# A change to a kernel

A Trainium2 kernel in Tile. Each change is traced through the code before it is run; then its result is given, and at the end why.

## The inputs

From the reference program:

~~~python
D_MODEL = 1024
BATCH = 1
SEQ = 512
DEPTH = 1
N_HEADS = 8
N_KV_HEADS = 2
HEAD_DIM = 64
GQA_GROUP = N_HEADS // N_KV_HEADS
ATTN_DIM = N_HEADS * HEAD_DIM
KV_DIM = N_KV_HEADS * HEAD_DIM
WINDOW = 128
ATTN_BLOCK = 128
ROT_DIM = HEAD_DIM // 4
ROPE_THETA = 500000.0
CONV_DIM = D_MODEL // 2
CONV_WIDTH = 3
SPLIT_SIZES = (ATTN_DIM, KV_DIM, KV_DIM, CONV_DIM, CONV_DIM, CONV_DIM, D_MODEL, D_MODEL)
PROJ_WIDTH = sum(SPLIT_SIZES)
SPLIT_POINTS = tuple(int(v) for v in np.cumsum(SPLIT_SIZES)[:-1])
N_GROUPS = 4
EXPERTS_PER_GROUP = 8
N_EXPERTS = N_GROUPS * EXPERTS_PER_GROUP
TOP_K = 2
D_FF_EXPERT = D_MODEL // 4
MOE_BLOCK = 128
NORM_EPS = 1e-6
MASK_VALUE = -1e30
DEPTH_2 = 2
GRID_W = 64
Q_BLOCK = 128
ROPE_THETA_2 = 10000.0
EPS = 1e-6
A_HEADS = 8
A_KV_HEADS = 2
B_HEADS = 8
B_Q_RANK = 384
B_KV_RANK = 256
B_NOPE = 64
B_ROPE = 32
B_V = 64
C_HEADS = 16
C_WIN_ROWS = 8
C_WIN_COLS = 16
D_FF = 4 * D_MODEL
A_Q = A_HEADS * HEAD_DIM
A_KV = A_KV_HEADS * HEAD_DIM
def setup_inputs(seed=0):
    out = dict(first_inputs(seed))
    for name, value in second_inputs(seed + 1).items():
        if name != "x":
            out[name + "_2"] = value
    return out
def setup_inputs(seed=0):
    import zlib
    import numpy as np
    out = dict(_drawn_inputs(seed))
    spreads = {}
    factors = {'q_norm_g': 7.567,
     'k_norm_g': 8.0,
     'attn_sink': 8.0,
     'b_router_group': 7.907,
     'b_router_expert': 5.142,
     'norm_mix_2': 4.155,
     'ev_a_q_norm_2': 8.0,
     'ev_a_k_norm_2': 8.0,
     'ev_b_q_norm_2': 8.0,
     'ev_b_kv_norm_2': 8.0,
     'od_rpb_2': 7.115}
    for name, (base, spread) in spreads.items():
        noise = np.random.default_rng([zlib.crc32(name.encode()), seed]).standard_normal(out[name].shape)
        drawn = base * np.exp(spread * noise) if base else spread * noise
        out[name] = __import__('jax').numpy.asarray(drawn.astype(out[name].dtype))
    for name, factor in factors.items():
        out[name] = (out[name] * factor).astype(out[name].dtype)
    return out
~~~

## The kernel

This version passes the check below. Parts that the changes do not touch are left out, as marked.

~~~python
from contextlib import ExitStack
import numpy as np
import concourse.bass as bass
import concourse.tile as tile
from concourse import mybir
F32 = mybir.dt.float32
F32R = mybir.dt.float32r
BF = mybir.dt.bfloat16
I32 = mybir.dt.int32
AF = mybir.ActivationFunctionType
OP = mybir.AluOpType
AX = mybir.AxisListType
T = 512
D = 1024
NB = 8
EPS = 1e-6
NEG = -1e30
NRAW = 3
NSPL = 4
SPL = 512
class Core:
    def __init__(self, ctx, tc, aps):
        self.tc, self.nc, self.a = tc, tc.nc, aps
        self.ctx = ctx
        self.const = ctx.enter_context(tc.tile_pool(name="const", bufs=1))
        self.slab = ctx.enter_context(tc.tile_pool(name="slab", bufs=1))
        self.wp = ctx.enter_context(tc.tile_pool(name="wp", bufs=1))
        self.tmp = ctx.enter_context(tc.tile_pool(name="tmp", bufs=1))
        self.ps = ctx.enter_context(tc.tile_pool(name="ps", bufs=1, space=bass.MemoryType.PSUM))
        self.dram = ctx.enter_context(tc.tile_pool(name="dr", bufs=1, space=bass.MemoryType.DRAM))
# ... lines 31 to 37 stand in the diff
        self.side = []
        self.due = []
        self.ratio = 1.0
        self.raw = {}
        self.spl = {}
    def add_job(self, ap, blocks, split=True, ring=0):
        j = len(self.jobs)
        self.jobs.append((ap, ring))
        gs, off = [], 0
        for w, n in blocks:
            if not split:
                gs.append((off, w * n, w))
                off += w * n
                continue
            while n:
                k = min(n, SPL // w)
                gs.append((off, w * k, w))
                off += w * k
                n -= k
        for i, (o, n, w) in enumerate(gs):
            self.groups.append((j, o, n, w, split, i == len(gs) - 1))
    def _dma(self):
        while self.n_dma < len(self.jobs):
            ap, ring = self.jobs[self.n_dma]
# ... lines 62 to 71 stand in the diff
        del self.raw[j]
        self.rings[self.jobs[j][1]][2] -= 1
        self._dma()
    def _split(self, upto):
        nc = self.nc
        while self.n_split < len(self.groups) and self.n_split <= upto:
            j, off, n, w, split, last = self.groups[self.n_split]
            if not split or j not in self.raw:
                break
            r = self.raw[j][:, off:off + n]
            h = self.wp.tile([128, SPL], F32R, name="wh", tag="wh", bufs=NSPL)
            l = self.wp.tile([128, SPL], F32R, name="wl", tag="wl", bufs=NSPL)
            nc.scalar.copy(h[:, :n], r)
# ... lines 85 to 89 left out
    def blk_w(self, ahead=NSPL - 1):
        g = self.cur
        j, off, n, w, split, last = self.groups[g]
# ... lines 93 to 102 left out
    def take_raw(self):
        j = self.groups[self.cur][0]
        self.cur += 1
        self.n_split = self.cur
        self._dma()
        return j, self.raw[j]
    def mark(self, label):
        pass
    def pool(self, es, name, side="left"):
        return es.enter_context(self.tc.tile_pool(name=name, bufs=1, side=side, reuse_waits="tile"))
    def bank(self, tag="acc"):
        bufs = {"acc": 2, "S": 3, "T": 2, "O": 1}[tag]
        return self.ps.tile([128, 512], F32, name="ps" + tag, tag=tag, bufs=bufs)
    def t512(self, dt=F32, tag="t", bufs=7, pool=None):
        return (pool or self.tmp).tile([128, 512], dt, name=tag, tag=tag, bufs=bufs)
    def run(self, main):
        n = 0.0
        for _ in main:
# ... lines 121 to 129 left out
    def later(self, n, f):
        self.due.append([n, f])
# ... lines 132 to 143 left out
    def mm3(self, acc, wh, wl, xh, xl, first, last):
        nc = self.nc
        nc.tensor.matmul(acc, wh, xh, start=first, stop=False)
        nc.tensor.matmul(acc, wh, xl, start=False, stop=False)
        nc.tensor.matmul(acc, wl, xh, start=False, stop=last)
    def block(self, nk, xh, xl, acc, first=True, last=True, x0=0):
        for k in range(nk):
            wh, wl = self.blk_w()
            self.mm3(acc[:wh.shape[1]], wh, wl, xh[:, x0 + k], xl[:, x0 + k],
                     first and k == 0, last and k == nk - 1)
            yield
    def split(self, src, h, l, scale=None):
        nc = self.nc
        if scale is None:
            nc.scalar.copy(h, src)
            nc.vector.tensor_sub(l, src, h)
        else:
            nc.scalar.activation(h, src, AF.Copy, scale=scale)
            nc.vector.scalar_tensor_tensor(l, src, scale, h, op0=OP.mult, op1=OP.subtract)
# ... lines 163 to 168 left out
        for _ in range(3):
# ... lines 170 to 173 left out
    def few(self, shape, dt=F32):
# ... lines 175 to 180 left out
    def norm_tokens(self, s, n=D):
        t = self.bank("T")
        self.token_sums(s, self.ones[:, 0:1], 1, t, 0)
        a = self.few((4,))
        self.nc.vector.tensor_scalar(a, t[:, :4], 1.0 / n, EPS, op0=OP.mult, op1=OP.add)
        r = self.tmp.tile([128, 4], F32, name="rcol", tag="rcol", bufs=3)
        self.nc.vector.tensor_copy(r, self.rsqrt(a, (4,)))
        return r
# ... lines 189 to 192 left out
    def row_tile(self, cols):
        out = self.tmp.tile([128, T], F32, name="rstd", tag="rstd", bufs=1)
        t = self.bank("T")
        self.rows(cols, t)
        self.nc.scalar.copy(out, t)
        return out
    def norm_begin(self, g0):
        H = self.slab.tile([128, NB, T], F32R, name="xh", tag="H")
        L = self.slab.tile([128, NB, T], F32R, name="xl", tag="L")
        s = self.tmp.tile([128, T], F32, name="ss", tag="ss", bufs=1)
        def done(d, xd):
            self.split(xd, H[:, d], L[:, d], self.gains[:, g0 + d:g0 + d + 1])
            self.square(s, xd, d)
        return H, L, s, done
    def square(self, s, x, d):
        if d == 0:
            self.nc.scalar.activation(s, x, AF.Square)
        else:
            q = self.t512()
            self.nc.scalar.activation(q, x, AF.Square)
            self.nc.gpsimd.tensor_add(s, s, q)
GAINS = dict(norm1=0, norm2=8, mix0=16, mix1=24, ffn0=32, ffn1=40, final=48, q=56, k=57, aq=58, ak=59,
             bq=60, bkv=63, convw=65, convb=77, sink=81)
NGAIN = 89
def setup(c):
    nc, a = c.nc, c.a
    c.gains = c.const.tile([128, NGAIN], F32, name="gains")
# ... lines 220 to 222 left out
    c.ident, c.ones, c.blk = cst[:, 0:128], cst[:, 128:256], cst[:, 256:384]
# ... lines 224 to 228 left out
def ffn(c, X, H, L, s, finish):
    nc = c.nc
    c.mark("ffn")
    with c.tc.tile_pool(name="ffn", bufs=1, reuse_waits="tile") as pool:
        us = {}
        st = {}
        def evac(acc, uh, ul):
            r = c.t512()
            r2 = c.t512()
            u = c.t512()
            nc.scalar.activation(r, acc, AF.Relu)
            nc.gpsimd.tensor_mul(r2, r, st["r2"])
# ... lines 241 to 248 left out
            st["r2"] = c.row_tile(st["q"])
# ... lines 250 to 262 left out
        def down(ch):
            uh, ul = us.pop(ch)
            for d in range(NB):
                acc = c.bank()
                yield from c.block(FC, uh, ul, acc)
                nc.vector.tensor_add(X[:, d], acc, X[:, d])
                if ch == 7:
                    finish(d)
# ... lines 271 to 278 left out
def final_norm(c, X, s, out):
    nc = c.nc
    c.mark("final")
    rstd = c.row_tile(c.norm_tokens(s))
    g0 = GAINS["final"]
# ... lines 284 to 296 left out
def lay_ffn(up, down):
    u = blocks(up, 32, 8).transpose(2, 1, 0, 3).reshape(32, 128, 1024)
    dn = blocks(down, 8, 32)
    jobs = []
# ... lines 301 to 311 left out
class Heads:
    def __init__(self, c, n, cos, sin, mask):
        self.c, self.n, self.cos, self.sin, self.mask = c, n, cos, sin, mask
        self.bank = c.bank("O")
    def take(self, acc, g, b, write):
# ... lines 317 to 319 left out
        nc.scalar.activation(z, acc, AF.Copy, scale=g)
# ... lines 321 to 323 left out
        def turn():
            t1 = c.t512()
            t2 = c.t512()
            nc.vector.stream_shuffle(t2, z, self.mask)
            nc.gpsimd.tensor_mul(t1, z, self.cos)
            nc.gpsimd.tensor_mul(t2, t2, self.sin)
            c.later(5, lambda: add(t1, t2))
        def add(t1, t2):
# ... lines 332 to 335 left out
    def scales(self, rcol):
        c, nc = self.c, self.c.nc
        n = 2 * self.n
        r2 = c.few((4,))
# ... lines 340 to 355 left out
def v_tokens(c, acc, V, rcol):
# ... lines 357 to 359 left out
    def turn():
        t = c.bank("T")
        for i in range(4):
            nc.tensor.transpose(t[:, i * 128:i * 128 + 128], vz[:, i * 128:i * 128 + 128], c.ident)
        nc.vector.tensor_mul(V, t.rearrange("p (i f) -> p i f", f=128), rcol[:, :, None].to_broadcast([128, 4, 128]))
# ... lines 365 to 380 left out
def pairs_attn(c, units, scores, scale, pv, sink=None, lag=2, ready=None):
# ... lines 382 to 385 left out
    def s_step(n):
# ... lines 387 to 393 left out
        src, w = scores(u, hh, i, nm, p)
        nc.scalar.activation(p[:, :w], src, AF.Exp, bias=nm, scale=scale(u, hh, i), accum_out=d["sm"][:, i, hh:hh + 1])
        d["p"][hh, i] = p
    def t_step(n):
# ... lines 398 to 406 left out
        src = t[:, :128 * len(kbs)].rearrange("p (a b) -> p a b", b=128)
# ... lines 408 to 413 left out
    def f_step(u):
# ... lines 415 to 417 left out
            e = c.at.tile([128, 4, 2], F32, name="es", tag="es", bufs=2)
# ... lines 419 to 421 left out
        rs = c.at.tile([128, 4, 2], F32, name="rs", tag="rs", bufs=2)
# ... lines 423 to 429 left out
        rb = c.t512()
# ... lines 431 to 450 left out
def w_jobs(c):
# ... lines 452 to 456 left out
    for j in range(4):
        c.add_job(a["w_in_g"][j], [(128, 16)])
    for j in range(2):
        c.add_job(a["w_ap"][j], [(128, 16)])
    for j in range(4):
        c.add_job(a["w_out"][j], [(128, 16)])
WSWAP = list(range(8, 16)) + list(range(8)) + list(range(16, 32))
class WindowPV:
    def __init__(self, c, V, vcol, oh, ol, bufs):
        self.c, self.V, self.vcol, self.oh, self.ol, self.bufs = c, V, vcol, oh, ol, bufs
# ... lines 467 to 473 left out
    def run(self, u, pt, o):
        nc = self.c.nc
        for kb in range(4):
            q = self.kbs(kb)
            for hh in range(2):
                v = self.vcol(u, hh)
                nc.tensor.matmul(o[64 * hh:64 * hh + 64, q[0] * 128:q[-1] * 128 + 128],
                                 self.V[:, kb, v:v + 64],
                                 pt[:, hh, 3 * kb + q[0] - kb + 1:3 * kb + q[-1] - kb + 2, :],
                                 start=kb == 0, stop=kb == 3, skip_group_check=True)
            yield
    def out(self, u, o, rb):
        t = self.c.t512()
        self.c.nc.vector.tensor_mul(t, o, rb)
        self.c.split(t, self.oh[:, u], self.ol[:, u])
class FullPV(WindowPV):
    def kbs(self, i):
        return range(4)
    def alloc(self, u):
        return self.c.slab.tile([128, 2, 4, T], F32, name="pt", tag="X")
    def dst(self, pt, hh, i):
        return pt[:, hh, :, i * 128:i * 128 + 128]
    def run(self, u, pt, o):
        for kb in range(4):
            for hh in range(2):
                v = self.vcol(u, hh)
# ... lines 500 to 506 stand in the diff
    H, L, s, done = c.norm_begin(GAINS["norm1"])
    xin = c.slab.tile([128, NB, T], F32, name="xin", tag="X")
    for d in range(NB):
        nc.sync.dma_start(xin[:, d], a["xT"][:, d])
        if d == 3:
            c._dma()
    for d in range(NB):
        done(d, xin[:, d])
    es1, es2, es3 = ExitStack(), ExitStack(), ExitStack()
    pool2 = c.pool(es1, "win2", "right")
    qst = pool2.tile([128, 4, 2, T], F32R, name="qst")
    oh, ol = qst[:, :, 0], qst[:, :, 1]
    chl = pool2.tile([128, 8, T], F32R, name="chl", tag="sga")
    ch, cl = chl[:, :4], chl[:, 4:]
    mg = c.slab.tile([128, NB, T], F32, name="mg", tag="X")
# ... lines 522 to 532 left out
    nc.vector.tensor_scalar(nsink, G[:, GAINS["sink"]:GAINS["sink"] + 8], -1.0, None, op0=OP.mult)
    st = {}
    def scores(u, hh, i, nm, sm):
# ... lines 536 to 539 left out
        p = c.bank("S")
        for part in range(2):
            nc.tensor.matmul(p[:, :w], qst[:, u, hh, i * 128:i * 128 + 128],
                             kst[:, kv, part, lo * 128:hi * 128 + 128], start=part == 0, stop=part == 1)
        m0 = (lo - i + 1) * 128
        nc.vector.tensor_tensor_reduce(out=sm[:, :w], in0=p[:, :w], in1=wm[:, m0:m0 + w], scale=1.0,
                                       scalar=-3e38, op0=OP.add, op1=OP.max, accum_out=nm)
        nc.vector.tensor_scalar(nm, nm, st["nf"][:, i, h:h + 1], nsink[:, h:h + 1], op0=OP.mult, op1=OP.min)
# ... lines 548 to 554 left out
    def evac(acc, out=None):
        z = c.t512(tag="z2", bufs=4, pool=pool2) if out is None else out
        nc.vector.tensor_mul(z, acc, st["rstd"])
# ... lines 558 to 562 left out
        st["rstd"] = c.row_tile(st["rcol"])
# ... lines 564 to 574 left out
    def main():
# ... lines 576 to 588 left out
        for j in range(4):
            zs = []
            for m in range(3):
                acc = c.bank()
                yield from c.block(8, H, L, acc)
                zs.append(evac(acc))
                if m == 1:
                    u = c.t512()
                    cv = c.t512()
                    nc.gpsimd.tensor_mul(u, zs[0], zs[1])
                    cw = lambda t: G[:, GAINS["convw"] + 4 * t + j:GAINS["convw"] + 4 * t + j + 1]
                    nc.scalar.activation(cv, u, AF.Identity, bias=G[:, GAINS["convb"] + j:GAINS["convb"] + j + 1],
                                         scale=cw(1))
                    nc.vector.scalar_tensor_tensor(cv[:, 1:], u[:, :T - 1], cw(0), cv[:, 1:], op0=OP.mult, op1=OP.add)
                    nc.vector.scalar_tensor_tensor(cv[:, :T - 1], u[:, 1:], cw(2), cv[:, :T - 1], op0=OP.mult, op1=OP.add)
            co = c.t512()
            nc.gpsimd.tensor_mul(co, cv, zs[2])
            c.split(co, ch[:, j], cl[:, j])
        for d in range(NB):
            acc = c.bank()
            yield from c.block(8, H, L, acc)
            z = evac(acc)
            nc.scalar.activation(z, z, AF.Tanh, scale=0.5)
            acc = c.bank()
            yield from c.block(4, ch, cl, acc)
            nc.vector.scalar_tensor_tensor(mg[:, d], z, 1.0, acc, op0=OP.add, op1=OP.mult)
        for d in range(NB):
            acc = c.bank()
            yield from c.block(8, H, L, acc)
            if d == 0:
                st["sga"] = pool2.tile([128, 8, T], F32, name="sga", tag="sga")
            evac(acc, st["sga"][:, d])
            nc.scalar.activation(st["sga"][:, d], st["sga"][:, d], AF.Tanh, scale=0.5)
# ... lines 622 to 624 left out
    mh = pool3.tile([128, NB, T], F32R, name="mh")
    ml = pool3.tile([128, NB, T], F32R, name="ml")
    def main2():
        for d in range(NB):
            acc = c.bank()
            yield from c.block(4, oh, ol, acc)
            t = c.t512()
            t2 = c.t512()
            nc.vector.scalar_tensor_tensor(t, sga[:, d], 1.0, acc, op0=OP.add, op1=OP.mult)
            nc.gpsimd.tensor_add(t2.rearrange("p (c r) -> p r c", r=8), t.rearrange("p (r c) -> p r c", r=8),
                                 mg[:, d].rearrange("p (r c) -> p r c", r=8))
# ... lines 636 to 644 stand in the diff
    nc = c.nc
    nn = {}
    c.mark("out")
    def main():
        c.ratio = 0
        xr = {}
        for d in range(NB):
            for e in range(d, min(NB, d + 2)):
                if e not in xr:
                    xr[e] = c.t512(tag="xres", bufs=3, pool=c.xpool)
                    nc.gpsimd.dma_start(xr[e], res(e))
            acc = c.bank()
            yield from c.block(8, mh, ml, acc)
            if d == 0:
                nn["n"] = norm()
            nc.vector.tensor_add(X[:, d], acc, xr[d])
            nn["n"][3](d, X[:, d])
    c.run(main())
    return nn["n"][:3]
def l0_jobs(c):
    a = c.a
    for j in range(5):
        c.add_job(a["ev_a"][j], [(128, 16)])
    c.add_job(a["ev_b"], [(128, 8), (32, 8)])
    c.add_job(a["ev_ukv"], [(128, 8), (512, 2)])
    for j in range(2):
        c.add_job(a["ev_uq"][j], [(96, 12)])
    for j in range(4):
        c.add_job(a["ev_out"][j], [(128, 16)])
ASWAP = list(range(16, 32)) + list(range(16))
BSWAP = list(range(8, 16)) + list(range(8)) + list(range(24, 32)) + list(range(16, 24))
class Cat:
    def __init__(self, *tiles):
        self.blocks = [t[:, i] for t in tiles for i in range(t.shape[1])]
    def __getitem__(self, ix):
        return self.blocks[ix[1]]
def l0(c, nn, res, norm):
    nc, a, G = c.nc, c.a, c.gains
    H, L, s = nn
    c.mark("l0")
    es = ExitStack()
    pool2 = c.pool(es, "ev2")
# ... lines 687 to 701 left out
        for part in range(2):
            nc.tensor.matmul(t, qa[:, u, hh, i * 128:i * 128 + 128], kA[:, u // 2, part], start=part == 0, stop=part == 1)
        nc.vector.tensor_reduce(nm, t, axis=AX.X, op=OP.max)
# ... lines 705 to 717 left out
        nc.vector.tensor_reduce(nm, t, axis=AX.X, op=OP.max)
# ... lines 719 to 728 left out
    def latent(n, g0, dst, tag):
        ss = c.tmp.tile([128, T], F32, name="ss", tag="ss", bufs=1)
# ... lines 731 to 735 left out
        def scale():
            t = c.bank("T")
            c.token_sums(ss, c.ones[:, 0:1], 1, t, 0)
            r2 = c.few((4,))
            nc.vector.tensor_mul(r2, st["rcol"], st["rcol"])
# ... lines 741 to 744 left out
            nc.vector.tensor_mul(o, c.rsqrt(v, (4,)), st["rcol"])
# ... lines 746 to 751 left out
        st["rstd"] = c.row_tile(st["rcol"])
# ... lines 753 to 764 left out
    def main():
# ... lines 766 to 782 left out
        acc = c.bank()
        yield from c.block(8, H, L, acc)
        z = c.t512(tag="z", bufs=4, pool=pool)
        nc.vector.tensor_mul(z[64:96], acc[:32], st["rstd"][:32])
# ... lines 787 to 810 left out
        for i in range(4):
            acc = c.bank()
            for k in range(2):
                x = [ckv[:, part, k, i * 128:i * 128 + 128] for part in range(2)]
                wh, wl = w[k]
# ... lines 816 to 840 left out
    X = c.slab.tile([128, NB, T], F32, name="x", tag="X")
    nn = outproj(c, Cat(qa[:, :, 0], ob[:, :, 0]), Cat(qa[:, :, 1], ob[:, :, 1]), X, res, norm)
# ... lines 843 to 877 left out
def l1(c, nn, res, norm):
    nc, a, G = c.nc, c.a, c.gains
    H, L, s = nn
    c.mark("l1")
    es = ExitStack()
    pool2 = c.pool(es, "od2")
    oh = pool2.tile([128, 8, T], F32R, name="oh")
# ... lines 885 to 893 left out
    raw = {}
    bms = {}
    def load_bias(g):
        raw[g] = pool.tile([128, 8, 4, 48], F32, name="bias", tag="bias", bufs=2)
        for qr in range(8):
            src = bass.AP(tensor=rp.tensor, offset=rp.offset + (g * 15 + qr) * 256,
# ... lines 900 to 910 left out
    def scores(u, hh, i, nm, sm):
        if i == 0:
            bms[hh] = qk[u][2][hh]
        q, k, _ = qk[u]
# ... lines 915 to 917 left out
        for part in range(2):
# ... lines 919 to 925 left out
    def main():
        load_bias(0)
        for half in range(2):
            accs = [c.bank(t) for t in (("S", "S", "S", "acc"), ("acc", "T", "T", "O"))[half]]
            for k in range(8):
                wh, wl = c.blk_w()
# ... lines 932 to 939 left out
                    st["rstd"] = c.row_tile(st["rcol"])
            for i in range(4):
                nc.scalar.activation(V[:, i, half * 512:half * 512 + 512], accs[i], AF.Copy,
                                     scale=st["rcol"][:, i:i + 1])
# ... lines 944 to 947 left out
        for u in range(8):
# ... lines 949 to 952 left out
            yield from c.block(8, H, L, acc)
            z = c.t512(tag="z", bufs=2, pool=pool)
            nc.vector.scalar_tensor_tensor(z, acc, 0.125, st["rstd"], op0=OP.mult, op1=OP.mult)
# ... lines 956 to 958 left out
            yield from c.block(8, H, L, acc)
            while u >= 1 and c.started < u:
                yield
            z = c.t512(tag="z", bufs=2, pool=pool)
            nc.vector.tensor_mul(z, acc, st["rstd"])
# ... lines 964 to 969 left out
    c.xpool = c.pool(es, "odx")
    X = c.slab.tile([128, NB, T], F32, name="x", tag="X")
    nn = outproj(c, oh, ol, X, res, norm)
    es.close()
    return X, nn
def lay_l1(i):
    o = {}
    w = i["od_w_qkv_2"][0]
    v = w[:, 2048:].reshape(2, 4, 128, 2, 512)
    o["od_v"] = v.transpose(3, 0, 2, 1, 4).reshape(4, 128, 2048)
# ... lines 980 to 982 left out
    r[:, :, :, 16:47] = i["od_rpb_2"][0].reshape(4, 4, 15, 31).transpose(0, 2, 1, 3)[:, ::-1, :, ::-1]
    o["rpb"] = r
    return o
def l1_constants():
    qc = np.repeat(np.arange(16), 8)[:, None]
    out = []
    for i, k0, n in ((1, 0, 48), (0, 0, 32), (3, 32, 32)):
        c = 16 * i + qc
        cs = np.clip(c - 8, 0, 48)
        kc = np.repeat(np.arange(k0, k0 + n), 8)[None]
        out.append(np.where((kc >= cs) & (kc < cs + 16), 0, NEG).astype(np.float32))
    return {"odmask": np.concatenate(out, axis=1)}
# ... lines 995 to 1018 stand in the diff
        nc.gpsimd.tensor_copy(self.tri, self.mc[:, 512:640])
# ... lines 1020 to 1025 stand in the diff
        nc = self.c.nc
        v = self.small(name + "v", 4, n)
        nc.vector.tensor_tensor(v, src, mx[:, :, None].to_broadcast([128, 4, n]), op=OP.is_equal)
        nc.vector.tensor_mul(v, v, desc[:, None, :].to_broadcast([128, 4, n]))
        vm = self.small(name + "m", 4)
        nc.vector.tensor_reduce(vm, v, axis=AX.X, op=OP.max)
# ... lines 1032 to 1045 stand in the diff
        eg = self.small("eg", 4, 4)
        nc.vector.tensor_sub(eg, gl, gm[:, :, None].to_broadcast([128, 4, 4]))
        nc.scalar.activation(eg, eg, AF.Exp)
        og = self.first("og", gl, gm, self.d4, 4)
        sel = self.small("sel", 4, 32)
        ogx = og[:, :, :, None].to_broadcast([128, 4, 4, 8])
        nc.vector.tensor_mul(sel.rearrange("p b (g e) -> p b g e", e=8), el.rearrange("p b (g e) -> p b g e", e=8), ogx)
        ei = self.small("ei", 4, 8)
        nc.vector.tensor_reduce(ei, sel.rearrange("p b (g e) -> p b e g", e=8), axis=AX.X, op=OP.add)
        m1 = self.small("m1", 4)
        m2 = self.small("m2", 4)
        nc.vector.tensor_reduce(m1, ei, axis=AX.X, op=OP.max)
        o1 = self.first("o1", ei, m1, self.d8, 8)
        e2 = self.small("e2", 4, 8)
        nc.vector.scalar_tensor_tensor(e2, o1, -3e38, ei, op0=OP.mult, op1=OP.add)
        nc.vector.tensor_reduce(m2, e2, axis=AX.X, op=OP.max)
        o2 = self.first("o2", e2, m2, self.d8, 8)
        o12 = self.small("o12", 4, 8)
        nc.vector.tensor_add(o12, o1, o2)
        A = self.small("A", 4, 32)
        A4 = A.rearrange("p b (g e) -> p b g e", e=8)
        nc.vector.tensor_mul(A4, ogx, o12[:, :, None, :].to_broadcast([128, 4, 4, 8]))
        Ab = self.small("Ab", 4, 32, dt=BF)
# ... lines 1069 to 1076 left out
        dm = self.small("dm", 4)
        nc.vector.tensor_sub(dm, m2, m1)
        ex = self.small("ex", 4)
        nc.scalar.activation(ex, dm, AF.Exp)
        gs = self.small("gs", 4)
        nc.vector.tensor_reduce(gs, eg, axis=AX.X, op=OP.add)
        den = self.small("den", 4)
        nc.vector.tensor_scalar(den, ex, 1.0, None, op0=OP.add)
        nc.vector.tensor_mul(den, den, gs)
        g1 = self.small("g1", 4)
        g2 = self.small("g2", 4)
        nc.vector.reciprocal(g1, den)
        nc.vector.tensor_mul(g2, g1, ex)
        gv = self.small("gv", 4, 8)
        nc.vector.tensor_mul(gv, o1, g1[:, :, None].to_broadcast([128, 4, 8]))
        nc.vector.tensor_mul(o2, o2, g2[:, :, None].to_broadcast([128, 4, 8]))
        nc.vector.tensor_add(gv, gv, o2)
# ... lines 1094 to 1103 stand in the diff
        nc.vector.tensor_copy(G3[1], Gp)
        nc.vector.tensor_sub(Gp, Gp, G3[1])
        nc.vector.tensor_copy(G3[2], Gp)
        self.pos = self.small("pos", 4, 32)
        nc.vector.scalar_tensor_tensor(self.pos, pt[:, :128].rearrange("p (b e) -> p b e", e=32), 1.0, A,
                                       op0=OP.add, op1=OP.mult)
        nc.vector.tensor_scalar(self.pos, self.pos, -1.0, None, op0=OP.add)
        cm = self.small("cm", 1)
        nc.vector.tensor_reduce(cm, pt[:, 128:160], axis=AX.X, op=OP.max)
        self.most = self.small("most", 1, dt=I32)
        nc.vector.tensor_copy(self.most, cm)
# ... lines 1115 to 1136 stand in the diff
                                            in_offset=bass.IndirectOffsetOnAxis(ap=idg, axis=0))
        return xg
    def turn(self, xg):
        c, nc = self.c, self.c.nc
        xt = self.pool2.tile([128, 8, 128], F32, name="xt", tag="xt", bufs=2)
        for h in range(2):
# ... lines 1143 to 1175 stand in the diff
        c, nc = self.c, self.c.nc
        for half in range(2):
            acc = c.bank("O" if half else "acc")
            for f in range(2):
                for e in range(2):
                    o = f * 1024 + half * 512
                    nc.tensor.matmul(acc[64 * e:64 * e + 64], ht[:, f, 64 * e:64 * e + 64], ws[e][:, o:o + 512],
                                     start=f == 0, stop=f == 1, skip_group_check=True)
            sl = slice(half * 512, half * 512 + 512)
# ... lines 1185 to 1191 stand in the diff
        c, nc = self.c, self.c.nc
        acc = c.bank()
        n = 0
        for Y, C in slots:
            for y in Y:
                nc.tensor.matmul(acc, y[:, d * 128:d * 128 + 128], C, start=n == 0, stop=n == 2 * len(slots) - 1)
                n += 1
        nc.vector.tensor_add(X[:, d], acc, X[:, d])
    def beyond(self, X):
# ... lines 1201 to 1289 stand in the diff
            xt[p + 1] = m.turn(xg.pop(p + 1))
        q = (p // 2 - 1) * 2
        ds = list(range(4)) if p % 2 == 0 else list(range(4, 8))
        if q >= 0:
            comb(q, ds[0])
            comb(q, ds[1])
        ht = m.turn_hid(hd)
# ... lines 1297 to 1305 stand in the diff
        if d == 0:
            c.mark("lastcomb")
        comb(NP - 2, d)
        if d == 0:
            nn = c.norm_begin(next_g)
        nn[3](d, X[:, d])
        nc.gpsimd.dma_start(c.xdr[:, d], X[:, d])
    m.es.close()
    return nn[:3]
# ... lines 1315 to 1321 stand in the diff
    dn = i["w_down_e"][0].reshape(NP, 2, 2, 128, 1024).transpose(0, 1, 3, 2, 4).reshape(NP, 2, 128, 2048)
    o["e_w"] = np.concatenate([gu, dn], axis=1)
    return o
def moe_constants():
    m = np.zeros((128, 664), np.float32)
    p = np.arange(128)
    m[:, :512] = np.arange(512)
# ... lines 1329 to 1335 left out
def feat3(w):
    return np.concatenate([feat(r) for r in w], axis=1)
def perm(x):
    return x.reshape(x.shape[:-1] + (8, 64)).swapaxes(-1, -2).reshape(x.shape)
def mblocks(w, order, per):
    kb = w.shape[0] // 128
    b = w.reshape(kb, 128, -1, 128).transpose(2, 1, 0, 3)[order]
    n = len(order) // per
    return b.reshape(n, per, 128, kb * 128).transpose(0, 2, 1, 3).reshape(n, 128, per * kb * 128)
def lay_window(i):
# ... lines 1346 to 1348 left out
    o["w_gccp"] = np.concatenate([mblocks(w, list(range(26, 34)), 1),
                                  mblocks(i["w_conv_proj"][0], list(range(8)), 1)], axis=2)
# ... lines 1351 to 1353 left out
    xT = i["x"][0].T.reshape(8, 128, 512).transpose(1, 0, 2)
    o["xT"] = xT
    o["xP"] = perm(xT)
# ... lines 1357 to 1364 left out
    return np.concatenate(cols, axis=1)
def rope_consts(theta, dim, pos):
    inv = np.power(np.float64(np.float32(theta)), (-np.arange(0, dim, 2, dtype=np.float32) / np.float32(dim)).astype(np.float64))
    ang = (pos.astype(np.float32)[None, :] * inv.astype(np.float32)[:, None]).astype(np.float64)
    cos, sin = np.cos(ang), np.sin(ang)
    return np.concatenate([cos, cos]).astype(np.float32), np.concatenate([-sin, sin]).astype(np.float32)
def constants():
# ... lines 1372 to 1379 left out
    wc, ws = np.ones((64, T), np.float32), np.zeros((64, T), np.float32)
    wc[:16], ws[:16] = c, s
    o["wcos"], o["wsin"] = np.tile(wc, (2, 1)), np.tile(ws, (2, 1))
# ... lines 1383 to 1388 left out
def layout(i):
    i = {k: np.asarray(v) for k, v in i.items()}
    o = {"gains": lay_gains(i)}
# ... lines 1392 to 1397 left out
def body(ctx, tc, a):
    ctx.enter_context(tc.manual_schedule())
    c = Core(ctx, tc, a)
    nc = c.nc
    w_jobs(c)
    moe_jobs(c)
    l0_jobs(c)
    ffn_jobs(c, "ffn0")
    l1_jobs(c)
    ffn_jobs(c, "ffn1")
# ... lines 1408 to 1414 stand in the diff
    def fin0(d):
        if d == 0:
            box["n"] = c.norm_begin(GAINS["mix1"])
        box["n"][3](d, X[:, d])
        nc.gpsimd.dma_start(c.xdr2[:, d], X[:, d])
    ffn(c, X, *nn, fin0)
    X, nn = l1(c, box["n"][:3], lambda d: c.xdr2[:, d], lambda: c.norm_begin(GAINS["ffn1"]))
    s = c.tmp.tile([128, T], F32, name="ss", tag="ss", bufs=1)
    def fin1(d):
        c.square(s, X[:, d], d)
    ffn(c, X, *nn, fin1)
    final_norm(c, X, s, a["out"])
def kernel(**inputs):
# ... lines 1428 to 1431 left out
    a = {n: nc.dram_tensor(n, v.shape, mybir.dt.from_np(v.dtype), kind="ExternalInput").ap() for n, v in arrays.items()}
    a["out"] = nc.dram_tensor("out", (128, NB, T), F32, kind="ExternalOutput").ap()
# ... lines 1434 to 1436 left out
    o = r.results[0]["out"].transpose(1, 0, 2).reshape(D, 64, 8)
    return np.ascontiguousarray(o.transpose(2, 1, 0).reshape(1, T, D))
~~~

## The check

Each version is built for the chip and then run in the instruction-level simulator with its race detector on. The run must end, and the outputs must be finite and agree with the reference within bounds. A version can fail by a data race, a semaphore race, a deadlock, NaN or inf, wrong values, a read of memory that it has not written, or a refusal by the build. The simulator fills memory that was never written with NaN and refuses most reads of bytes that still belong to an earlier tile. Tile gives a tile its slot at its first write; tiles of one tag take their slots in the order in which the code first writes them, while other ready work may be reordered; a deadlock over slots is found when the kernel is built.

## Change 1, to the kernel above

~~~diff
--- before.py
+++ after.py
@@ -31,7 +31,8 @@
         self.jobs = []
         self.groups = []
         self.n_dma = 0
-        self.rings = [[self.wp, NRAW, 0], None]
+        raw = lambda: self.wp.tile([128, 2048], F32, name="raw", tag="raw", bufs=NRAW)
+        self.rings = [[raw, NRAW, 0], None, None]
         self.n_split = 0
         self.cur = 0
         self.blk_off = 0
@@ -62,10 +63,11 @@
             r = self.rings[ring]
             if r is None or r[2] == r[1]:
                 break
-            t = r[0].tile([128, 2048], F32, name="raw", tag="raw", bufs=r[1])
+            t = r[0]()
             r[2] += 1
-            n = ap.shape[1]
-            self.nc.sync.dma_start(t[:, :n], ap)
+            n = int(np.prod(ap.shape[1:]))
+            o = t[:, :n]
+            self.nc.sync.dma_start(o if len(ap.shape) == 2 else o.rearrange("p (a b) -> p a b", a=ap.shape[1]), ap)
             self.raw[self.n_dma] = t
             self.n_dma += 1
     def _free(self, j):
@@ -500,7 +502,7 @@
                 self.c.nc.tensor.matmul(o[64 * hh:64 * hh + 64], self.V[:, kb, v:v + 64], pt[:, hh, kb],
                                         start=kb == 0, stop=kb == 3, skip_group_check=True)
             yield
-def window(c, norm):
+def window(c):
     nc, a = c.nc, c.a
     G = c.gains
     c.mark("win")
@@ -636,9 +638,9 @@
             c.split(t2, mh[:, d], ml[:, d], 0.5)
     c.run(main2())
     es1.close()
-    c.moe = Moe(c)
+    m = c.moe = Moe(c)
     X = c.slab.tile([128, NB, T], F32, name="x", tag="X")
-    nn = outproj(c, mh, ml, X, lambda d: a["xP"][:, d], norm)
+    nn = outproj(c, mh, ml, X, lambda d: a["xP"][:, d], m.norm)
     es3.close()
     return X, nn
 def outproj(c, mh, ml, X, res, norm):
@@ -995,24 +997,36 @@
 NE = 32
 NP = 16
 CAP = 64
-NEXP = 5
+NI = 12
 def moe_jobs(c):
-    a = c.a
-    c.add_job(a["w_r"], [(36, 8)])
-    for n in range(6 * NP):
-        c.add_job(a["e_w"][n // 6, n % 6], [(2048, 1)], split=False, ring=int(n % (NRAW + NEXP) >= NRAW))
+    for n in range(3 * NP):
+        w = c.a["e_w"][n // 3]
+        o = 2 * (n % 3)
+        ring = (2, 2, 1, 1, 0)[n % 5]
+        if ring:
+            c.add_job(w[o:o + 2].rearrange("e p n -> p e n"), [(4096, 1)], split=False, ring=ring)
+        else:
+            for e in range(2):
+                c.add_job(w[o + e], [(2048, 1)], split=False, ring=0)
 class Moe:
     def __init__(self, c):
         self.es = ExitStack()
         self.c = c
         self.pool = pool = c.pool(self.es, "moe", "right")
-        c.rings[1] = [pool, NEXP, 0]
+        self.turns = 0
+        c.rings[1] = [lambda: pool.tile([128, 4096], F32, name="ew", tag="ew", bufs=2), 2, 0]
+        c.rings[2] = [self.slab, 2, 0]
         c._dma()
         nc, a = c.nc, c.a
         self.rb = pool.tile([128, 36], F32, name="rb")
         self.mc = pool.tile([128, 664], F32, name="mc")
+        wr = pool.tile([128, 8, 36], F32, name="wr")
+        nc.gpsimd.dma_start(wr, a["w_r"])
         nc.gpsimd.dma_start(self.rb, a["rbias"])
         nc.gpsimd.dma_start(self.mc, a["mcst"])
+        self.wh = pool.tile([128, 8, 36], F32R, name="wrh")
+        self.wl = pool.tile([128, 8, 36], F32R, name="wrl")
+        c.split(wr, self.wh, self.wl)
         self.iota = self.mc[:, 0:512]
         self.tri = pool.tile([128, 128], BF, name="tri")
         self.onesb = pool.tile([128, 128], BF, name="onesb")
@@ -1020,6 +1034,30 @@
         nc.gpsimd.memset(self.onesb, 1.0)
         self.d4, self.d8 = self.mc[:, 640:644], self.mc[:, 644:652]
         self.hrows = c.dram.tile([T, D], F32, name="hrows")
+    def slab(self):
+        tag = "HL"[self.turns % 2]
+        self.turns += 1
+        return self.c.slab.tile([128, 4096], F32, name="es" + tag, tag=tag)
+    def norm(self):
+        c, nc = self.c, self.c.nc
+        s = c.tmp.tile([128, T], F32, name="ss", tag="ss", bufs=1)
+        self.lacc = c.bank("O")
+        g0 = GAINS["norm2"]
+        def done(d, xd):
+            h, l = c.t512(F32R), c.t512(F32R)
+            c.split(xd, h, l, c.gains[:, g0 + d:g0 + d + 1])
+            c.square(s, xd, d)
+            def pe():
+                c.mm3(self.lacc[:36], self.wh[:, d], self.wl[:, d], h, l, d == 0, d == NB - 1)
+                t = c.bank("T")
+                for b in range(4):
+                    nc.tensor.transpose(t[:, b * 128:b * 128 + 128], xd[:, b * 128:b * 128 + 128], c.ident)
+                hr = c.t512()
+                nc.scalar.copy(hr, t)
+                nc.scalar.dma_start(self.hrows.rearrange("(b p) d -> p b d", p=128)[:, :, d * 128:d * 128 + 128],
+                                    hr.rearrange("p (b d) -> p b d", d=128))
+            c.later(4, pe)
+        return None, None, s, done
     def small(self, name, *shape, dt=F32):
         return self.pool.tile([128, *shape], dt, name=name)
     def first(self, name, src, mx, desc, n):
@@ -1032,14 +1070,18 @@
         o = self.small(name + "o", 4, n)
         nc.vector.tensor_tensor(o, v, vm[:, :, None].to_broadcast([128, 4, n]), op=OP.is_equal)
         return o
-    def route(self, lg):
+    def route(self, s):
         c, nc = self.c, self.c.nc
+        rcol = c.norm_tokens(s)
+        lg = c.t512()
+        nc.scalar.copy(lg[:36], self.lacc[:36])
         t = c.bank("T")
         for b in range(4):
             nc.tensor.transpose(t[:, b * 36:b * 36 + 36], lg[:36, b * 128:b * 128 + 128], c.ident[:36, :36])
         LT = self.small("LT", 4, 36)
-        nc.vector.tensor_add(LT, t[:, :144].rearrange("p (b e) -> p b e", e=36),
-                             self.rb[:, None, :].to_broadcast([128, 4, 36]))
+        nc.vector.tensor_mul(LT, t[:, :144].rearrange("p (b e) -> p b e", e=36),
+                             rcol[:, :, None].to_broadcast([128, 4, 36]))
+        nc.vector.tensor_add(LT, LT, self.rb[:, None, :].to_broadcast([128, 4, 36]))
         gl, el = LT[:, :, 0:4], LT[:, :, 4:36]
         gm = self.small("gm", 4)
         nc.vector.tensor_reduce(gm, gl, axis=AX.X, op=OP.max)
@@ -1094,10 +1136,17 @@
         Gf = self.small("Gf", 4, 32)
         nc.vector.tensor_mul(Gf.rearrange("p b (g e) -> p b g e", e=8), ogx,
                              gv[:, :, None, :].to_broadcast([128, 4, 4, 8]))
-        self.G8 = self.small("G8", 4, NP, 8, dt=BF)
-        nc.gpsimd.tensor_copy(self.G8[:, :, :, 0:2],
+        self.info = self.small("info", 4, NP, NI, dt=BF)
+        nc.gpsimd.memset(self.info[:, :, :, 11:12], 0.0)
+        nc.gpsimd.tensor_copy(self.info[:, :, :, 0:2],
                               self.mc[:, 652:660].rearrange("p (b o t) -> p b o t", o=1, t=2).to_broadcast([128, 4, NP, 2]))
-        G3 = [self.G8[:, :, :, 2 + i:8:3] for i in range(3)]
+        r3 = self.small("r3", 4, 3, dt=BF)
+        for i in range(3):
+            nc.vector.tensor_copy(r3[:, :, i], rcol)
+            if i < 2:
+                nc.vector.tensor_sub(rcol, rcol, r3[:, :, i])
+        nc.gpsimd.tensor_copy(self.info[:, :, :, 8:11], r3[:, :, None, :].to_broadcast([128, 4, NP, 3]))
+        G3 = [self.info[:, :, :, 2 + i:8:3] for i in range(3)]
         Gp = Gf.rearrange("p b (n e) -> p b n e", e=2)
         nc.vector.tensor_copy(G3[0], Gp)
         nc.vector.tensor_sub(Gp, Gp, G3[0])
@@ -1115,22 +1164,24 @@
         self.idc = self.small("idc", NP)
         self.idg = self.small("idg", NP, dt=I32)
         self.gate = self.small("gate", NP)
-    def slots(self, n, pos, G8, idc, idg, gate):
+        self.rs = self.small("rs", NP)
+    def slots(self, n, pos, info, idc, idg, gate, rs):
         c, nc = self.c, self.c.nc
-        oh = self.pool.tile([128, 4, 8, CAP], BF, name="oh", tag="oh", bufs=2)[:, :, :2 * n]
+        oh = self.pool.tile([128, 4, 8, CAP], BF, name="oh", tag="oh", bufs=1)[:, :, :2 * n]
         nc.vector.tensor_tensor(oh, self.iota[:, None, None, :CAP].to_broadcast([128, 4, 2 * n, CAP]),
                                 pos[:, :, :, None].to_broadcast([128, 4, 2 * n, CAP]), op=OP.is_equal)
         t = c.bank("T")
         for pp in range(n):
             for b in range(4):
-                nc.tensor.matmul(t[:, pp * 8:pp * 8 + 8], oh[:, b, 2 * pp:2 * pp + 2, :].rearrange("p e s -> p (e s)"),
-                                 G8[:, b, pp], start=pp == 0 and b == 0, stop=b == 3, skip_group_check=True)
-        si = self.pool.tile([128, 4, 8], F32, name="si", tag="si", bufs=2)[:, :n]
-        nc.vector.tensor_copy(si, t[:, :8 * n].rearrange("p (a b) -> p a b", b=8))
+                nc.tensor.matmul(t[:, pp * NI:pp * NI + NI], oh[:, b, 2 * pp:2 * pp + 2, :].rearrange("p e s -> p (e s)"),
+                                 info[:, b, pp], start=pp == 0 and b == 0, stop=b == 3, skip_group_check=True)
+        si = self.pool.tile([128, 4, NI], F32, name="si", tag="si", bufs=2)[:, :n]
+        nc.vector.tensor_copy(si, t[:, :NI * n].rearrange("p (a b) -> p a b", b=NI))
         nc.vector.scalar_tensor_tensor(idc, si[:, :, 0], -1.0, si[:, :, 1], op0=OP.add, op1=OP.add)
         nc.vector.tensor_scalar(idg, idc, 0.0, None, op0=OP.max)
         nc.vector.tensor_reduce(gate[0:64], si[0:64, :, 2:5], axis=AX.X, op=OP.add)
         nc.vector.tensor_reduce(gate[64:128], si[64:128, :, 5:8], axis=AX.X, op=OP.add)
+        nc.vector.tensor_reduce(rs, si[:, :, 8:11], axis=AX.X, op=OP.add)
     def gather(self, idg):
         xg = self.pool2.tile([128, D], F32, name="xg", tag="xg", bufs=2)
         self.c.nc.gpsimd.indirect_dma_start(out=xg, out_offset=None, in_=self.hrows,
@@ -1143,33 +1194,31 @@
             t = c.bank("T")
             for d in range(4):
                 nc.tensor.transpose(t[:, d * 128:d * 128 + 128], xg[:, (4 * h + d) * 128:(4 * h + d) * 128 + 128], c.ident)
-            src = t.rearrange("p (d s) -> p d s", s=128)
-            if h:
-                nc.vector.tensor_copy(xt[:, 4 * h:4 * h + 4], src)
-            else:
-                nc.scalar.copy(xt[:, 4 * h:4 * h + 4], src)
+            g = c.gains[:, GAINS["norm2"] + 4 * h:GAINS["norm2"] + 4 * h + 4]
+            nc.vector.tensor_mul(xt[:, 4 * h:4 * h + 4], t.rearrange("p (d s) -> p d s", s=128),
+                                 g[:, :, None].to_broadcast([128, 4, 128]))
         return xt
-    def gu(self, xt, w):
+    def gu(self, xt, w, rs):
         c, nc = self.c, self.c.nc
         acc = c.bank("S")
         for h in range(2):
-            ws = [w(h, e) for e in range(2)]
+            ws = w()
             for k in range(4):
                 for e in range(2):
                     nc.tensor.matmul(acc[64 * e:64 * e + 64], xt[:, 4 * h + k, 64 * e:64 * e + 64],
                                      ws[e][:, k * 512:k * 512 + 512], start=h + k == 0, stop=h == 1 and k == 3,
                                      skip_group_check=True)
-        sl = self.pool2.tile([128, 256], F32, name="sl", tag="sl", bufs=2)
-        hd = self.pool2.tile([128, 256], F32, name="hd", tag="hd", bufs=2)
-        nc.scalar.activation(sl, acc[:, :256], AF.Silu)
-        nc.vector.tensor_mul(hd, sl, acc[:, 256:])
+        sl = c.wp.tile([128, 256], F32, name="sl", tag="wl", bufs=NSPL)
+        hd = c.wp.tile([128, 256], F32, name="hd", tag="wl", bufs=NSPL)
+        nc.scalar.activation(sl, acc[:, :256], AF.Silu, scale=rs)
+        nc.vector.scalar_tensor_tensor(hd, acc[:, 256:], rs, sl, op0=OP.mult, op1=OP.mult)
         return hd
     def turn_hid(self, hd):
         c, nc = self.c, self.c.nc
         t = c.bank("T")
         for f in range(2):
             nc.tensor.transpose(t[:, f * 128:f * 128 + 128], hd[:, f * 128:f * 128 + 128], c.ident)
-        ht = self.pool2.tile([128, 2, 128], F32, name="ht", tag="ht", bufs=2)
+        ht = c.wp.tile([128, 2, 128], F32, name="ht", tag="wl", bufs=NSPL)
         nc.scalar.copy(ht, t[:, :256].rearrange("p (f s) -> p f s", s=128))
         return ht
     def down(self, ht, ws, gate, Y):
@@ -1185,7 +1234,7 @@
             nc.scalar.activation(Y[0][:, sl], acc, AF.Copy, scale=gate)
             nc.vector.scalar_tensor_tensor(Y[1][:, sl], acc, gate, Y[0][:, sl], op0=OP.mult, op1=OP.subtract)
     def spread(self, idc):
-        C = self.pool2.tile([128, T], F32R, name="C", tag="C", bufs=4)
+        C = self.c.wp.tile([128, T], F32R, name="C", tag="wh", bufs=NSPL)
         self.c.nc.vector.tensor_scalar(C, self.iota, idc, None, op0=OP.is_equal)
         return C
     def comb(self, X, d, slots):
@@ -1201,89 +1250,80 @@
         c, nc, tc = self.c, self.c.nc, self.c.tc
         most = nc.values_load(self.most[0:1, 0:1], min_val=0, max_val=T, skip_runtime_bounds_check_because="a count of tokens")
         posd = c.dram.tile([NP, 128, 8], F32, name="posd")
-        g8d = c.dram.tile([NP, 128, 32], BF, name="g8d")
+        infod = c.dram.tile([NP, 128, 4 * NI], BF, name="infod")
         with tc.If(most > CAP):
             for b in range(4):
                 nc.sync.dma_start(posd.rearrange("n p (b e) -> b p n e", e=2)[b],
                                   self.pos[:, b].rearrange("p (n e) -> p n e", e=2))
-                nc.sync.dma_start(g8d.rearrange("n p (b e) -> b p n e", e=8)[b], self.G8[:, b])
+                nc.sync.dma_start(infod.rearrange("n p (b e) -> b p n e", e=NI)[b], self.info[:, b])
             with tc.For_i(0, NP, 1) as i:
                 ps = self.pool.tile([128, 8], F32, name="bps")
-                g8 = self.pool.tile([128, 4, 1, 8], BF, name="bg8")
+                info = self.pool.tile([128, 4, 1, NI], BF, name="binfo")
                 one = bass.ds(i, 1)
                 nc.sync.dma_start(ps, posd[one].rearrange("o p n -> p (o n)"))
-                nc.sync.dma_start(g8.rearrange("p b o e -> p (b o e)"), g8d[one].rearrange("o p n -> p (o n)"))
+                nc.sync.dma_start(info.rearrange("p b o e -> p (b o e)"), infod[one].rearrange("o p n -> p (o n)"))
                 for r in range(1, T // CAP):
                     nc.vector.tensor_scalar(ps, ps, -float(CAP), None, op0=OP.add)
                     idc = self.pool.tile([128, 1], F32, name="bidc")
                     idg = self.pool.tile([128, 1], I32, name="bidg")
                     gate = self.pool.tile([128, 1], F32, name="bgate")
-                    self.slots(1, ps.rearrange("p (b e) -> p b e", e=2), g8, idc, idg, gate)
+                    rs = self.pool.tile([128, 1], F32, name="brs")
+                    self.slots(1, ps.rearrange("p (b e) -> p b e", e=2), info, idc, idg, gate, rs)
                     ew = c.a["e_w"]
-                    W = [c.slab.tile([128, 2, 2048], F32, name="bw%d" % e, tag="HL"[e]) for e in range(2)]
-                    for h in range(2):
+                    turned = self.turn(self.gather(idg))
+                    def load(n):
+                        W = self.ytile(n % 2).bitcast(F32).rearrange("p a b -> p (a b)")
                         for e in range(2):
-                            nc.sync.dma_start(W[e][:, h], ew[one, 2 * h + e].rearrange("o p n -> p (o n)"))
-                    hd = self.gu(self.turn(self.gather(idg)), lambda h, e: W[e][:, h])
-                    ht = self.turn_hid(hd)
-                    Wd = c.slab.tile([128, 2, 2048], F32, name="bwd", tag="H")
-                    for e in range(2):
-                        nc.sync.dma_start(Wd[:, e], ew[one, 4 + e].rearrange("o p n -> p (o n)"))
-                    Y = c.slab.tile([128, 2, D], F32R, name="by", tag="L")
-                    self.down(ht, [Wd[:, 0], Wd[:, 1]], gate, [Y[:, 0], Y[:, 1]])
+                            nc.sync.dma_start(W[:, 2048 * e:2048 * e + 2048], ew[one, 2 * n + e].rearrange("o p n -> p (o n)"))
+                        return [W[:, :2048], W[:, 2048:]]
+                    ws = [load(0), load(1)]
+                    ht = self.turn_hid(self.gu(turned, lambda: ws.pop(0), rs))
+                    wd = load(2)
+                    Y = self.ytile(1)
+                    self.down(ht, wd, gate, [Y[:, 0], Y[:, 1]])
                     C = self.spread(idc)
                     for d in range(NB):
                         self.comb(X, d, [([Y[:, 0], Y[:, 1]], C)])
+    def ytile(self, part):
+        return self.pool2.tile([128, 4, D], F32R, name="y", tag="y%d" % part)
 def moe(c, X, nn, next_g):
     nc = c.nc
-    G = c.gains
-    H, L, s = nn
     c.mark("moe")
-    g0 = GAINS["norm2"]
     m = c.moe
-    pool = m.pool2 = c.pool(m.es, "moe2")
-    rstd = c.row_tile(c.norm_tokens(s))
-    lacc = c.bank()
-    for _ in c.block(8, H, L, lacc):
-        pass
-    lg = c.t512()
-    nc.vector.tensor_mul(lg[:36], lacc[:36], rstd[:36])
-    m.route(lg)
-    for d in range(NB):
-        z = c.t512()
-        nc.scalar.activation(z, X[:, d], AF.Copy, scale=G[:, g0 + d:g0 + d + 1])
-        nc.gpsimd.tensor_mul(z, z, rstd)
-        t = c.bank("S")
-        for b in range(4):
-            nc.tensor.transpose(t[:, b * 128:b * 128 + 128], z[:, b * 128:b * 128 + 128], c.ident)
-        hr = c.t512()
-        nc.scalar.copy(hr, t)
-        nc.sync.dma_start(m.hrows.rearrange("(b p) d -> p b d", p=128)[:, :, d * 128:d * 128 + 128],
-                          hr.rearrange("p (b d) -> p b d", d=128))
-    for bi in range(4):
-        sl = slice(4 * bi, 4 * bi + 4)
-        m.slots(4, m.pos[:, :, 8 * bi:8 * bi + 8], m.G8[:, :, sl], m.idc[:, sl], m.idg[:, sl], m.gate[:, sl])
+    m.pool2 = c.pool(m.es, "moe2")
+    m.route(nn[2])
+    def slots(p, n):
+        sl = slice(p, p + n)
+        m.slots(n, m.pos[:, :, 2 * p:2 * p + 2 * n], m.info[:, :, sl], m.idc[:, sl], m.idg[:, sl], m.gate[:, sl], m.rs[:, sl])
+    gather = lambda p: m.gather(m.idg[:, p:p + 1])
+    slots(0, 2)
     m.beyond(X)
-    yh = c.slab.tile([128, 4, D], F32R, name="yh", tag="H")
-    yl = c.slab.tile([128, 4, D], F32R, name="yl", tag="L")
+    yh, yl = m.ytile(0), m.ytile(1)
     C = {}
-    Y = {p: (yh[:, p % 4], yl[:, p % 4]) for p in range(NP - 2)}
+    Y = {p: (yh[:, p % 4], yl[:, p % 4]) for p in range(NP)}
     held = []
-    def w_gu(h, e):
+    def w():
         j, r = c.take_raw()
         held.append(j)
-        return r
+        if c.jobs[j][1]:
+            return [r[:, :2048], r[:, 2048:]]
+        j, r2 = c.take_raw()
+        held.append(j)
+        return [r, r2]
     def release():
         while held:
             c._free(held.pop(0))
     comb = lambda q, d: m.comb(X, d, [(Y[q], C[q]), (Y[q + 1], C[q + 1])])
-    gather = lambda p: m.gather(m.idg[:, p:p + 1])
     c.mark("experts")
     xg = {0: gather(0), 1: gather(1)}
     xt = {0: m.turn(xg.pop(0))}
     for p in range(NP):
-        hd = m.gu(xt.pop(p), w_gu)
+        hd = m.gu(xt.pop(p), w, m.rs[:, p:p + 1])
         release()
+        if p == 0:
+            slots(2, 2)
+        elif p in (1, 2, 3):
+            slots(4 * p, 4)
         if p + 2 < NP:
             xg[p + 2] = gather(p + 2)
         if p + 1 < NP:
@@ -1297,9 +1337,7 @@
         if q >= 0:
             comb(q, ds[2])
             comb(q, ds[3])
-        if p >= NP - 2:
-            Y[p] = [pool.tile([128, D], F32R, name="yt", tag="xg" if p == NP - 2 else "xt", bufs=2) for _ in range(2)]
-        m.down(ht, [w_gu(0, e) for e in range(2)], m.gate[:, p:p + 1], Y[p])
+        m.down(ht, w(), m.gate[:, p:p + 1], Y[p])
         release()
         C[p] = m.spread(m.idc[:, p:p + 1])
     for d in range(NB):
@@ -1315,7 +1353,7 @@
 def lay_moe(i):
     o = {}
     wr = np.concatenate([i["w_router_group"][0], i["w_router_expert"][0]], axis=1)
-    o["w_r"] = wr.reshape(8, 128, 36).transpose(1, 0, 2).reshape(128, 288)
+    o["w_r"] = wr.reshape(8, 128, 36).transpose(1, 0, 2)
     o["rbias"] = np.broadcast_to(np.concatenate([i["b_router_group"][0], i["b_router_expert"][0]]), (128, 36))
     gu = np.concatenate([i["w_gate_e"][0], i["w_up_e"][0]], axis=2)
     gu = gu.reshape(NP, 2, 2, 4, 128, 512).transpose(0, 2, 1, 4, 3, 5).reshape(NP, 4, 128, 2048)
@@ -1408,7 +1446,7 @@
     setup(c)
     c.xdr = c.dram.tile([128, NB, T], F32, name="xdr")
     c.xdr2 = c.dram.tile([128, NB, T], F32, name="xdr2")
-    X, nn = window(c, lambda: c.norm_begin(GAINS["norm2"]))
+    X, nn = window(c)
     nn = moe(c, X, nn, GAINS["mix0"])
     X, nn = l0(c, nn, lambda d: c.xdr[:, d], lambda: c.norm_begin(GAINS["ffn0"]))
     box = {}
~~~

### Trace

1. Hunks in order.
- `rings`: entry 0 becomes a tile maker; a third ring is added.
- `_dma`: calls `r[0]()`; for 3-D sources the destination `o` is viewed `p a b`.
- `window`: drops `norm`, passes `m.norm`.
- `moe_jobs`: 48 job pairs on rings (2,2,1,1,0); the `w_r` job is removed.
- `Moe.__init__`: tag `ew` (2 × 16 KiB), ring 2 on slab tags H and L, tiles `wr`, `wrh`, `wrl`.
- `norm`: `lacc` in bank O, transposes in T, `hrows` written from a deferred `pe`.
- `route`: takes `s`, scales by `rcol`.
- `info`: 12 columns, `r3`, `rs`; `oh` goes to bufs=1.
- `turn`, `gu`, `turn_hid`, `spread`: gains and `rs` applied late; tiles move to tags `wl` and `wh`.
- `beyond`: weights go into `ytile` tags y0, y1.
- `moe`: `slots` interleaved; Y for all 16 pairs in `yh`, `yl`.
- `lay_moe`, `body`: `w_r` stays [128,8,36]; new call.

2. Jobs. n=0: ring 2, `w[0:2]`; n=1: ring 2, `w[2:4]`; n=2: ring 1, `w[4:6]`; n=3: ring 1; n=4: ring 0, two jobs; n=45, 46: ring 2; n=47: ring 1. Each pair p takes n=3p, 3p+1 in `gu` (held together) and 3p+2 in `down`. The worst demand of one `gu` is two tiles of one ring, or two `raw` tiles plus one other, against capacities 2, 2 and 3. `release()` follows every `gu` and `down`, so `self.raw[j]` exists at each `take_raw`. The rearrange gives [128,2,2048], matching `e p n -> p e n`.

3. Slab turns. `turns` alternates H, L. Ring-2 jobs arrive in adjacent pairs (n%5 = 0, 1) and are freed in take order, so job n=5 (H) is issued only after n=0 (H) was freed. For p=3 `gu` holds n=9 (raw) and n=10 (H); `down` takes n=11 (L); n=15 needs H, freed after that `gu`. A tile is 4096×4 = 16 KiB, equal to [128,8,512] F32R. The window's H and L are last read in the `sga` loop, before `Moe(c)`. After n=46, `norm_begin(next_g)` takes H and L from tiles read by `gu(15)`, which stands earlier in the code. No cycle.

4. Can a weight DMA block the sync queue? `_dma` breaks at the first job whose ring is full. Once its ring is full, a job is emitted only after `_free`, which for an expert tile follows the last matmul on the old tile. The `w_out` jobs precede the MoE jobs in job order. `beyond` issues sync DMAs into y0 and y1, whose earlier tenants are inside the same branch.

5. Deferred `pe`. `done(7, ...)` is the last statement of `main`; `c.later(4, pe)` leaves `pe` for d=7 pending when the generator ends. If it were not flushed, `route` would read an `lacc` lacking block 7 and `hrows` columns 896 to 1023 would be unwritten. The tail of `run` (lines 121 to 129) is left out, so this is not decided by printed lines.

6. Tag `t`, bufs 7, in `norm`. d=0 takes h, l (no q), then hr; d≥1 takes h, l, q, then hr. `c.block(8, ...)` yields 8 times per d, so `pe(d)` falls inside block d+1, before `done(d+1)`. At most h, l, q, hr plus one earlier set are live; every reader of an old slot is emitted before the seventh later tile. `xr` has its own tag.

7. Bank O. `lacc` accumulates 24 matmuls with `start` only at d=0; `outproj` uses `acc`, the transposes use T, so no other start clears its bits. The Trainium skill, "PSUM — Partial Sum Buffer", states that a first matmul clears bits only in its own bank. `nc.scalar.copy(lg[:36], self.lacc[:36])` reads the 36 written partitions and frees O before `down` asks for it.

8. Mathematics. The logit is W·(g·x), transposed, times `rcol` per token, plus `rb`: the same as before. `hrows` holds raw x. In `turn`, partitions are features of block 4h+d, and `gains[:, norm2+4h+d]` matches. In `gu`, partitions are slots, so `rs` is the right per-partition scale: silu(rs·a)·(rs·b). `rcol` is destroyed by the subtractions only after the `LT` multiply; three bf16 parts carry about 24 bits. Empty slots get rs=0, hd=0 and idg=0, all finite.

9. `info` coverage. Columns 0:2 come from the copy, 2:8 from `G3` (2,5; 3,6; 4,7), 8:11 from `r3`, 11 from the memset. All 12 are written before `slots`. Output `t[:, pp*12:pp*12+12]` reaches column 48; `start` only on the first matmul, disjoint columns afterwards, which is the idiom that page allows.

10. Slot schedule. `slots(0,2)` writes 0,1; p=0 writes 2,3 before `gather(2)`; p=1 writes 4 to 7 before `gather(3)`; p=2 writes 8 to 11; p=3 writes 12 to 15. `gather(4)` runs at p=2. Every column of `idg`, `rs`, `gate`, `idc` is written ahead of its read.

11. Y ring. `down(14)` writes slot 2, last read as Y[10]; q=(p//2−1)·2 gives q=10 at p=12, 13, finished. At p=14, 15, q=12 reads slots 0, 1 while slots 2, 3 are written. The last comb reads 14, 15. No overwrite of a live slot.

12. Tags `wh`, `wl`, bufs 4. C[p] live: at the end of p=3, C2, C3, and C0, C1 whose last comb (ds[3]) precedes `spread(3)`. C4 reuses C0's slot. Could prefetched split tiles for l0 take these slots and deadlock? `_split` is reached through `blk_w` and breaks on `not split`; `take_raw` does not call it. On `wl`, sl, hd, ht take three slots per p, each read before the next p.

13. `beyond`, traced at build. y0 and y1 hold W0, W1; `load(2)` retakes y0 after `gu`; Y retakes y1 while `wd` sits in y0. `bitcast(F32)` makes source and destination both F32, so the sync DMA has no cast; the Trainium skill, "DMA: Bandwidth & Descriptors", restricts casts to GpSimd. The size is 4×1024×4 = 16 KiB = 4096 elements. In the passing code no matmul operand was an F32 view of an F32R tile; whether the builder takes it, the Trainium skill does not say.

14. Space. Pool `moe`: `raw` 40 KiB becomes `ew` 32 KiB; `oh` saves 4 KiB; `wr`, `wrh`, `wrl` add 3456 B; `info` adds 512 B. Pool `moe2`: y0, y1 add 32 KiB; sl, hd, ht, C remove 2+2+2+8 = 14 KiB. Net at the expert phase is about +10 KiB, after `es3.close()` has freed `mh` and `ml` (32 KiB). During `outproj` usage falls by about 8 KiB. The full total needs left-out lines.

15. Operands. GpSimd touches only SBUF; `hrows` is written from `hr` in SBUF by the scalar queue and read by the gather through the same DRAM tile. Each vector op has one PSUM input.

16. Weighing. No printed line gives a certain fault. The open points are the flush of the last `pe`, the space of `moe2`, and the bitcast tile. The riskiest new access is the ring-2 DMA into tags H and L; it is closed by `if r is None or r[2] == r[1]: break` with alternating `turns` and in-order `release()`. The forecast is a pass.

Verdict before the run: it passes the check (chance of passing: 62 in 100).

### Result

The version passed the check.

## Why change 1 passed

A near version read memory that it had not written, or went out of bounds:

~~~text
RuntimeError: Attempt to read data for sbuf tensor info_3003 (id: 486) accessed memory that's potentially conflicting with
  - z2_1879 (line 119, 
~~~

From that version to this one:

~~~diff
--- before.py
+++ after.py
@@ -1138,4 +1138,5 @@
                              gv[:, :, None, :].to_broadcast([128, 4, 4, 8]))
         self.info = self.small("info", 4, NP, NI, dt=BF)
+        nc.gpsimd.memset(self.info[:, :, :, 11:12], 0.0)
         nc.gpsimd.tensor_copy(self.info[:, :, :, 0:2],
                               self.mc[:, 652:660].rearrange("p (b o t) -> p b o t", o=1, t=2).to_broadcast([128, 4, NP, 2]))
~~~

The weakest place was the widened `info` tile. `NI = 12`, but the copies fill only eleven columns: `0:2` from `mc`, `2:8` through `G3` (2,5; 3,6; 4,7) and `8:11` from `r3`. The matmul in `slots` takes `info[:, b, pp]`, all twelve columns, and the DMA in `beyond` reads `self.info[:, b]` whole. Only `nc.gpsimd.memset(self.info[:, :, :, 11:12], 0.0)` writes column 11.

The rule comes from the check and the message: the simulator refuses most reads of bytes that still belong to an earlier tile. Without the memset it refused a read of `info_3003` that conflicts with `z2_1879`. Tag `z2` lives in pool `win2`, side `"right"`; pool `moe` opens on the same side after `es1.close()`, so column 11 still held `z2` data. The printed part of the message names no instruction; the reader is likely the first matmul of `slots(0, 2)`, which precedes `m.beyond(X)`. In the earlier kernel the same matmul read `G8`, whose eight columns were all written.

On a chip the omission would likely be harmless (not run): column 11 of the moving operand reaches only column 11 of each group in `t` and `si`, and the reads of `si` stop at `8:11`.

The trace in hindsight. Step 9 decided it: it counted the `info` columns and found 11 covered by the memset. Step 16 ranked the ring-2 DMA riskiest; the near version's fault lay in `info`.

Step 15 is false in "Each vector op has one PSUM input": at most one; `tensor_add(LT, LT, ...)` has none. Step 1 is false in "48 job pairs": the loop has 48 turns, 39 of them add one job of two weight blocks and the 9 with `n % 5 == 4` add two jobs, 57 jobs in all.

Steps 5, 6, 12 and 14 rested on left-out lines (the rest of `run` and of `blk_w`, pool totals). The pass settles, for build and simulator, that the last `pe` is emitted, that `moe2` fits, and that the builder accepts the `bitcast(F32)` operand. No run shows whether `most > CAP` held, so execution of `beyond` stays open.

To carry over. When a tile gains columns or padding, list the writer of every column and compare it with the widest read, including a matmul or DMA that takes the whole row although later code ignores the pad.
